# A change to a kernel

A Trainium2 kernel in raw Bass. Each change is traced through the code before it is run; then its result is given, and at the end why.

## The inputs

From the reference program:

~~~python
D_MODEL = 1024
BATCH = 1
SEQ = 1024
DEPTH = 1
CHUNK = 64
GDN_DK = 128
GDN_DV = 128
GDN_HEADS = D_MODEL // GDN_DV
GDN_QK_W = GDN_HEADS * GDN_DK
GDN_V_W = GDN_HEADS * GDN_DV
GDN_CONV = 4
GDN_CONV_W = 2 * GDN_QK_W + GDN_V_W
L2_EPS = 1e-6
RMS_EPS = 1e-6
SWA_HEAD_DIM = 64
SWA_Q_HEADS = D_MODEL // SWA_HEAD_DIM
SWA_KV_HEADS = 2
SWA_GROUP = SWA_Q_HEADS // SWA_KV_HEADS
SWA_Q_W = SWA_Q_HEADS * SWA_HEAD_DIM
SWA_KV_W = SWA_KV_HEADS * SWA_HEAD_DIM
WINDOW = 128
WIN_CHUNKS = WINDOW // CHUNK
N_BUCKETS = 32
MAX_DISTANCE = 128
PROJ_SIZES = (GDN_CONV_W, GDN_V_W, GDN_HEADS, GDN_HEADS, SWA_Q_W, SWA_KV_W, SWA_KV_W, D_MODEL, D_MODEL)
PROJ_WIDTH = sum(PROJ_SIZES)
N_GROUPS = 4
EXPERTS_PER_GROUP = 8
N_EXPERTS = N_GROUPS * EXPERTS_PER_GROUP
TOP_K = 2
EXPERT_FF = D_MODEL // 2
EXPERT_BLOCK = 256
LN_EPS = 1e-5
DEEPNORM_ALPHA = (2 * DEPTH) ** 0.25
DEEPNORM_BETA = (8 * DEPTH) ** -0.25
kernel_name = 'hybrid_gdn_swa_sink_hmoe_deepnorm_block'
~~~

The reference program's inputs, by name, type and shape:

~~~text
x: float32 [1, 1024, 1024]
c: float32 [1, 1024]
ln_in_g: float32 [1024]
ln_in_b: float32 [1024]
rel_bias: float32 [32, 16]
w_ada: float32 [1, 1024, 6144]
b_ada: float32 [1, 6144]
w_in: float32 [1, 1024, 7440]
conv_w: float32 [1, 4, 3072]
a_log: float32 [1, 8]
dt_bias: float32 [1, 8]
gdn_norm_w: float32 [1, 128]
sinks: float32 [1, 16]
w_out: float32 [1, 1024, 1024]
ln1_g: float32 [1, 1024]
ln1_b: float32 [1, 1024]
w_group: float32 [1, 1024, 4]
b_group: float32 [1, 4]
w_router: float32 [1, 1024, 32]
b_router: float32 [1, 32]
w_gate: float32 [1, 32, 1024, 512]
w_up: float32 [1, 32, 1024, 512]
w_down: float32 [1, 32, 512, 1024]
ln2_g: float32 [1, 1024]
ln2_b: float32 [1, 1024]
~~~

## The kernel

This version passes the check below. Parts that the changes do not touch are left out, as marked.

~~~python
from contextlib import ExitStack
import numpy as np
import concourse.bass as bass
from concourse import mybir
F32 = mybir.dt.float32
F16 = mybir.dt.float16
U32 = mybir.dt.uint32
I32 = mybir.dt.int32
ALU = mybir.AluOpType
ACT = mybir.ActivationFunctionType
X = mybir.AxisListType.X
P = 128
D = 1024
T = 1024
KC = D // P
TC = T // P
CHUNK = 64
H = 8
QH = 16
DH = 64
KEYS = 3 * CHUNK
# ... lines 22 to 25 left out
E = 32
FF = 512
NB = 2 * T // P + E
# ... lines 29 to 31 left out
ALPHA = 2.0 ** 0.25
W_SCALE = 64.0
# ... lines 34 to 83 left out
class Steps:
    def __init__(self, eng, sem):
        self.eng, self.sem, self.base, self.n = eng, sem, 0, 0
    def __call__(self, instruction):
        instruction.then_inc(self.sem, 1)
        self.n += 1
    def settle(self):
        self.eng.wait_ge(self.sem, self.base + self.n)
    def loop(self, start, end, per):
        base, n = self.base, self.n
        with self.eng.Fori(start, end) as i:
            self.base = base + n + (i - start) * per
            self.n = 0
            yield i
            assert self.n == per, (self.n, per)
        self.base, self.n = base, n + (end - start) * per
class Memory:
    def __init__(self, nc, ctx):
        self.nc, self.ctx, self.sems = nc, ctx, []
    def sem(self, name):
        self.sems.append(self.nc.alloc_semaphore(name=name))
        return self.sems[-1]
# ... lines 106 to 109 left out
    def sb(self, name, shape, dt=F32, ctx=None):
        return (ctx or self.ctx).enter_context(self.nc.sbuf_tensor(name, shape, dt))
    def const(self, name, rows=P):
# ... lines 113 to 117 left out
def prepare(nc, m, a):
    with ExitStack() as ctx:
# ... lines 120 to 126 left out
        stats = m.sb("ln_stats", [P, TC, 2, 6], ctx=ctx)
        mv = m.sb("ln_mean_var", [P, TC, 2], ctx=ctx)
        rstd = m.sb("ln_rstd", [P, TC], ctx=ctx)
        std = m.sb("ln_std", [P, TC], ctx=ctx)
        eps = m.sb("ln_eps", [P, 1], ctx=ctx)
# ... lines 132 to 135 left out
        u32_ok, hi_ok = m.sem("u_float32_ready"), m.sem("u_high_ready")
# ... lines 137 to 140 left out
        var_ok, std_ok, z_ok, ada_ok = m.sem("var_ready"), m.sem("std_ready"), m.sem("z_ready"), m.sem("ada_ready")
        zt, ut_ok = m.sem("z_transposed"), m.sem("ut_ready")
        dve_p, z_out, ada_out = m.sem("dve_steps_prepare"), m.sem("z_stored"), m.sem("ada_rows_stored")
        ps = m.ps
# ... lines 145 to 151 left out
        block = ctx.enter_context(nc.Block())
# ... lines 153 to 169 left out
        def _(pool):
            for c in range(TC):
                pool.wait_ge(z_ok, c + 1)
                pool.dma_start(z_view[:, c, :], x[:, c, :]).then_inc(z_out, 16)
            for n in range(2 * KC):
                k, cols = n // 2, slice((n % 2) * 512, (n % 2) * 512 + 512)
                pool.wait_ge(hi_ok, n + 1)
                nc.gpsimd.tensor_tensor(m.u[:, 1, k, cols], u32[:, n % 4, :], m.u[:, 0, k, cols], ALU.subtract).then_inc(ut_ok, 1)
            pool.wait_ge(z_out, 16 * TC)
        @block.tensor
        def _(pe):
# ... lines 181 to 198 left out
            def turn(n):
                k, half = n // 2, n % 2
# ... lines 201 to 214 left out
        def _(act):
# ... lines 216 to 223 left out
            def modulate(n):
                k, half = n // 2, n % 2
# ... lines 226 to 230 left out
                nc.scalar.activation(u32[:, n % 4, :], ps[:, 2 + n % 4, :], ACT.Identity,
                                     scale=m.mod[:, 0, k:k + 1], bias=m.mod[:, 1, k:k + 1]).then_inc(u32_ok, 1)
# ... lines 233 to 292 left out
def attention(nc, m, a):
    with ExitStack() as ctx:
# ... lines 295 to 297 left out
        w_in, hi_ok, lo_ok = [m.sem("w_attention_in0"), m.sem("w_attention_in1")], m.sem("w_attention_high"), m.sem("w_attention_low")
# ... lines 299 to 303 left out
        bias = m.sb("bias", [P, QH, KEYS], ctx=ctx)
# ... lines 305 to 317 left out
        zeroed, dve_p, turns = m.sem("attention_zeroed"), m.sem("dve_steps_attention"), m.sem("mask_turns")
        ps, sinks = m.ps, m.small[:, 16:32]
        w = a["w_in"][0].rearrange("(k p) n -> p k n", p=P)
        bias_dram = nc.dram_tensor("bias_scratch", (P, QH, 320), F32, kind="Internal").ap()
        block = ctx.enter_context(nc.Block())
        @block.sync
        def _(sp):
            sp.dma_start(rel[:], a["rel_bias"]).then_inc(rel_in, 16)
            for p in range(5):
                if p >= 2:
                    sp.wait_ge(lo_ok, p - 1)
                sp.dma_start(w_ring[:, p % 2, :, 0:2 * P], w[:, :, QB0 + p * 2 * P:QB0 + (p + 1) * 2 * P]).then_inc(w_in[p % 2], 16)
            sp.dma_start(w_ring[:, 0, :, 2 * P:], w[:, :, BA0:BA0 + 16]).then_inc(w_in[0], 16)
            sp.wait_ge(bias_rows, 1)
            sp.dma_start(bias_dram.rearrange("i h x -> h i x"), rel_rows[:].rearrange("h (o x) -> h o x", o=1).to_broadcast([QH, P, 320])
                         ).then_inc(bias_out, 16)
            sp.wait_ge(bias_out, 16)
            sp.dma_start(bias[:], bass.AP(tensor=bias_dram.tensor, offset=127, ap=[[QH * 320 - 1, P], [320, QH], [1, KEYS]])).then_inc(bias_in, 16)
        @block.tensor
        def _(pe):
            pe.wait_ge(rel_in, 16)
            pe.matmul(ps[0:QH, 7, 0:320], rel[:], m.const("one_hot", BUCKETS), start=True, stop=True).then_inc(bias_mm, 1)
            for n in range(18):
                j, half = n // 2, n % 2
# ... lines 342 to 394 left out
        def _(act):
# ... lines 396 to 403 left out
            for n in range(16):
                j, half = n // 2, n % 2
# ... lines 406 to 408 left out
                nc.scalar.activation(qt[:, j, half * 512:half * 512 + 512], ps[:, n % 4, :], ACT.Identity,
                                     scale=DH ** -0.5 / W_SCALE).then_inc(proj_used, 1)
# ... lines 411 to 435 left out
        def _(dve):
# ... lines 437 to 445 left out
            def split_low(p):
                dve.wait_ge(hi_ok, p + 1)
                if p >= 2:
                    dve.wait_ge(proj_mm, (p - 1) * 4)
                n = WIDE if p == 4 else 2 * P
                nc.vector.scalar_tensor_tensor(w16[:, p % 2, 1, :, 0:n], w_ring[:, p % 2, :, 0:n], W_SCALE, w16[:, p % 2, 0, :, 0:n],
                                               ALU.mult, ALU.subtract).then_inc(lo_ok, 1)
# ... lines 453 to 517 left out
def project(nc, m, a):
    PAIRS, NORMED = 12, 8
    with ExitStack() as ctx:
        w_ring = m.sb("w_qkv_ring", [P, 2, KC, 2 * P], ctx=ctx)
        w16 = m.sb("w_qkv_split", [P, 2, 2, KC, 2 * P], F16, ctx=ctx)
        hi_ok, lo_ok = m.sem("w_qkv_high_ready"), m.sem("w_qkv_low_ready")
        raw = m.sb("conv_in", [P, 2, 4 + T], ctx=ctx)
        acc = m.sb("conv_out", [P, 2, T], ctx=ctx)
        silu = m.sb("qkv_silu", [P, 2, 2, T], ctx=ctx)
# ... lines 527 to 530 left out
        eps = m.sb("norm_eps", [P, 1], ctx=ctx)
        w_in = [m.sem("w_qkv_in0"), m.sem("w_qkv_in1")]
        mm, copied, conv_ok, silu_ok, sq_ok = (m.sem(n) for n in ("qkv_summed", "qkv_copied", "conv_ready", "qkv_silu_ready", "squares_ready"))
        norm_mm, root_ok, unit_ok, zeroed, dve_p = (m.sem(n) for n in ("norms_summed", "norms_ready", "qk_unit_ready", "project_zeroed", "dve_steps_project"))
        stored = [m.sem("qkv_stored0"), m.sem("qkv_stored1")]
        yb_out = m.sem("attention_stored")
        ps = m.ps
        w = a["w_in"][0].rearrange("(k p) n -> p k n", p=P)
        conv = m.vecs[:, VEC_N:].rearrange("p (t n) -> p t n", t=4)
        block = ctx.enter_context(nc.Block())
        @block.sync
        def _(sp):
            def load(p, side):
                sp.dma_start(w_ring[:, side], w[:, :, bass.ds(p * 2 * P, 2 * P)]).then_inc(w_in[side], 16)
            load(0, 0)
            load(1, 1)
            sp.dma_start(m.yb_dram.rearrange("n p t -> p n t"), m.yb[:]).then_inc(yb_out, 16)
            with sp.Fori(1, PAIRS // 2) as i:
                for side in range(2):
                    sp.wait_ge(lo_ok, 2 * i - 1 + side)
                    load(2 * i + side, side)
            sp.wait_ge(yb_out, 16)
# ... lines 553 to 587 left out
        def _(act):
# ... lines 589 to 606 left out
            def roots(p):
# ... lines 608 to 610 left out
                nc.scalar.activation(inv[:].rearrange("p b (h t) -> p (b h) t", h=2), ps[:, 4:8, :], ACT.Sqrt,
                                     bias=eps[:, 0:1]).then_inc(root_ok, 1)
# ... lines 613 to 648 left out
        def _(dve):
# ... lines 650 to 652 left out
            def split_low(p, side):
                dve.wait_ge(hi_ok, p + 1)
                if not isinstance(p, int) or p >= 2:
                    dve.wait_ge(mm, p * 2 - 2)
                nc.vector.scalar_tensor_tensor(w16[:, side, 1], w_ring[:, side], W_SCALE, w16[:, side, 0], ALU.mult, ALU.subtract
                                               ).then_inc(lo_ok, 1)
# ... lines 659 to 689 left out
        def _(pool):
            def store(p, b, source):
                pool.dma_start(m.qkv_dram[bass.ds(p * 2 + b, 1)].rearrange("o p t -> p (o t)"), source).then_inc(stored[b], 16)
# ... lines 693 to 713 left out
def delta_rule(nc, m, a):
    with ExitStack() as ctx:
# ... lines 716 to 731 left out
        S = lambda name: sems[name]
        ps = m.ps
# ... lines 734 to 736 left out
        over = lambda name, k=0: m.const(name)[:, k * P:(k + 1) * P].rearrange("p (o t) -> p o t", o=1).to_broadcast([P, H, P])
        block = ctx.enter_context(nc.Block())
        @block.sync
        def _(sp):
            sp.dma_start(tiles[:], qkv[:, :, 0:P]).then_inc(S("qkv_in"), 16)
            with sp.Fori(1, TC) as c:
                sp.wait_ge(S("tok_mm"), c * 2)
                sp.wait_ge(S("qg_ok"), c)
                sp.dma_start(tiles[:], qkv[:, :, bass.ds(c * P, P)]).then_inc(S("qkv_in"), 16)
# ... lines 746 to 799 left out
                        last = pe.transpose(ps[:, 4 + 2 * i + h // 4, (h % 4) * P:(h % 4 + 1) * P], tiles[:, 16 - 8 * i + h, :], m.const("ident"))
# ... lines 801 to 974 left out
                nc.vector.tensor_tensor(t_[:], cm[:, 0], over("ident"), ALU.add).then_inc(S("t0_ok"), 1)
# ... lines 976 to 1068 left out
def merge(nc, m, a):
    with ExitStack() as ctx:
# ... lines 1071 to 1077 left out
        eps = m.sb("rms_eps", [P, 1], ctx=ctx)
# ... lines 1079 to 1081 left out
        sq_ok, rms_mm, rms_ok, unit_ok, mm, sig_ok, used, merged_ok, dve_p, eps_ok = (m.sem("merge_" + n) for n in (
            "squares", "rms_summed", "rms_ready", "unit_ready", "gates_summed", "sigmoids", "gates_used", "ready", "dve_steps", "eps"))
        turns, hi_ok, lo_ok = m.sem("merge_turns"), m.sem("w_gates_high_ready"), m.sem("w_gates_low_ready")
        ps = m.ps
# ... lines 1086 to 1093 left out
        block = ctx.enter_context(nc.Block())
        @block.sync
        def _(sp):
            def load(n, side):
                for j, first in enumerate((Z0, GA0, GB0)):
                    sp.dma_start(w_ring[:, side, j], w[:, :, bass.ds(n * P + first, P)]).then_inc(w_in[side], 16)
                sp.dma_start(yb[:, side, :], m.yb_dram[bass.ds(n, 1)].rearrange("o p t -> p (o t)")).then_inc(yb_in[side], 16)
# ... lines 1101 to 1184 left out
        def _(dve):
# ... lines 1186 to 1188 left out
            def split_low(i, side):
                dve.wait_ge(hi_ok, 2 * i + side + 1)
                if not isinstance(i, int):
                    dve.wait_ge(mm, i * 6 - 3 + 3 * side)
                nc.vector.scalar_tensor_tensor(w16[:, side, :, 1], w_ring[:, side], W_SCALE, w16[:, side, :, 0], ALU.mult, ALU.subtract
                                               ).then_inc(lo_ok, 1)
            def gated(n, side, i):
# ... lines 1196 to 1203 left out
                dve.wait_ge(used, n + 1)
# ... lines 1205 to 1217 left out
            def split_out_low(q):
                dve.wait_ge(hi_ok, H + q + 1)
                ks = slice(3 * q, min(3 * q + 3, KC))
                nc.vector.scalar_tensor_tensor(m.w_out[:, 1, ks, :], out_piece(q), W_SCALE, m.w_out[:, 0, ks, :], ALU.mult, ALU.subtract
                                               ).then_inc(lo_ok, 1)
# ... lines 1223 to 1233 left out
def mix(nc, m, a):
    with ExitStack() as ctx:
        z = m.sb("z_tile", [P, 2, D], ctx=ctx)
        rows = m.sb("alpha_ln_in_rows", [P, 2, D], ctx=ctx)
        ln1 = m.sb("ln1_rows", [P, 2, D], ctx=ctx)
        second = m.sb("u2_rows_scale_shift", [P, 2, D], ctx=ctx)
        mods = m.sb("gate1_shift2_scale2_rows", [P, 3, D], ctx=ctx)
        part = m.sb("mix_gated", [P, D], ctx=ctx)
        un = m.sb("u2_tile", [P, 2, D], ctx=ctx)
        us = m.sb("u2_tile_split", [P, 2, 2, D], F16, ctx=ctx)
        u2 = m.sb("u2_transposed", [P, 2, KC, P], ctx=ctx)
        stats = m.sb("ln1_stats", [P, 2, 6], ctx=ctx)
        mv = m.sb("ln1_mean_var", [P, 2], ctx=ctx)
        std = m.sb("ln1_std", [P, 1], ctx=ctx)
        rstd = m.sb("ln1_rstd", [P, 1], ctx=ctx)
        eps = m.sb("ln1_eps", [P, 1], ctx=ctx)
        wr = m.sb("w_router", [P, KC, 36], ctx=ctx)
        z_in = [m.sem("mix_z_in0"), m.sem("mix_z_in1")]
# ... lines 1252 to 1259 stand in the diff
        z_view = m.z_dram.rearrange("(c p) d -> p c d", p=P)
        u2_view = m.u2_dram.rearrange("(c p) s d -> p c s d", p=P)
        block = ctx.enter_context(nc.Block())
        @block.sync
        def _(sp):
            sp.dma_start(rows[:, 0, :], a["ln_in_g"].rearrange("(o d) -> o d", o=1).to_broadcast([P, D])).then_inc(rows_in, 16)
            sp.dma_start(rows[:, 1, :], a["ln_in_b"].rearrange("(o d) -> o d", o=1).to_broadcast([P, D])).then_inc(rows_in, 16)
            sp.dma_start(ln1[:, 0, :], a["ln1_g"].to_broadcast([P, D])).then_inc(ln1_in, 16)
            sp.dma_start(ln1[:, 1, :], a["ln1_b"].to_broadcast([P, D])).then_inc(ln1_in, 16)
            for r in range(3):
                sp.dma_start(mods[:, r, :], m.ada_dram[2 + r:3 + r, :].to_broadcast([P, D])).then_inc(ln1_in, 16)
            for c in range(2):
                sp.dma_start(z[:, c, :], z_view[:, c, :]).then_inc(z_in[c], 16)
            sp.dma_start(wr[:, :, 0:GROUPS], a["w_group"][0].rearrange("(k p) n -> p k n", p=P)).then_inc(wr_in, 16)
            sp.dma_start(wr[:, :, GROUPS:], a["w_router"][0].rearrange("(k p) n -> p k n", p=P)).then_inc(wr_in, 16)
            for c in range(TC):
                if c + 2 < TC:
                    sp.wait_ge(z_free, c + 1)
                    sp.dma_start(z[:, c % 2, :], z_view[:, c + 2, :]).then_inc(z_in[c % 2], 16)
                sp.wait_ge(hi_ok, c + 1)
                sp.wait_ge(lo_ok, c + 1)
# ... lines 1281 to 1284 left out
        def _(pe):
            def product(c):
                if c >= 2:
                    pe.wait_ge(used, c - 1)
# ... lines 1289 to 1294 left out
            def turn(c):
                pe.wait_ge(u_ok, c + 1)
# ... lines 1297 to 1316 left out
        def _(act):
            for c in range(TC):
                act.wait_ge(var_ok, c + 1)
                nc.scalar.activation(std[:], mv[:, 1:2], ACT.Sqrt, bias=eps[:, 0:1]).then_inc(std_ok, 1)
                act.wait_ge(u_ok, c + 1)
                if c >= 2:
                    act.wait_ge(stored[c % 2], 16 * (c // 2))
                nc.scalar.activation(us[:, c % 2, 0, :], un[:, c % 2, :], ACT.Identity).then_inc(hi_ok, 1)
                act.wait_ge(zt_mm, c + 1)
# ... lines 1326 to 1348 stand in the diff
            for r in range(2):
# ... lines 1350 to 1363 stand in the diff
                for s in range(2):
                    step(nc.vector.bn_stats(stats[:, s, :], part[:, s * 512:(s + 1) * 512]))
                step.settle()
                nc.vector.bn_aggr(mv[:], stats[:]).then_inc(var_ok, 1)
                dve.wait_ge(std_ok, c + 1)
                step(nc.vector.reciprocal(rstd[:], std[:]))
                step.settle()
                nc.vector.tensor_scalar(m.z1[:, c, :], part[:], mv[:, 0:1], rstd[:, 0:1], ALU.subtract, ALU.mult).then_inc(z1_ok, 1)
                dve.wait_ge(z1_ok, c + 1)
                if c >= 2:
                    dve.wait_ge(zt_mm, c - 1)
                    dve.wait_ge(hi_ok, c - 1)
                step(nc.vector.tensor_tensor(uc, m.z1[:, c, :], second[:, 0, :], ALU.mult))
                step.settle()
# ... lines 1378 to 1383 stand in the diff
def route(nc, m, a):
    with ExitStack() as ctx:
        g4 = m.sb("group_steps", [P, 3, TC, GROUPS], ctx=ctx)
# ... lines 1387 to 1402 left out
        bx = m.sb("block_experts", [P, 2, NB - E], ctx=ctx)
        empty = m.sb("slot_row_or_none", [P, NB], ctx=ctx)
        second = m.sb("slot_second_choice", [P, NB], ctx=ctx)
# ... lines 1406 to 1411 stand in the diff
        gl, el = m.logits[:, :, 0:GROUPS], m.logits[:, :, GROUPS:]
        iota = m.const("iota")
        b3 = lambda ap, n: ap.rearrange("p (c o) -> p c o", o=1).to_broadcast([P, ap.shape[1], n])
        over = lambda ap, n: ap.rearrange("p (o e) -> p o e", o=1).to_broadcast([P, n, ap.shape[1]])
        block = ctx.enter_context(nc.Block())
        @block.sync
        def _(sp):
# ... lines 1419 to 1424 stand in the diff
            pe.matmul(ps[:, 0, 0:TC * E], m.const("before"), e32[:, 5], start=True, stop=False)
            pe.matmul(ps[:, 0, 0:TC * E], m.const("ones"), pre[:, 0:TC, :], start=False, stop=True)
            pe.matmul(ps[:, 1, 0:E], m.const("ones"), pre[:, TC, :], start=True, stop=True).then_inc(rank_mm, 1)
            for n in range(2 * TC):
                pe.wait_ge(pairs, n + 1)
                pe.matmul(ps[:, 2, 0:2 * NB], lhs[:, n % 4, :], rhs[:, n % 4].rearrange("p j b -> p (j b)"),
                          start=(n == 0), stop=(n == 2 * TC - 1)).then_inc(table_mm, 1)
        @block.scalar
        def _(act):
            nc.scalar.activation(m.ident[:], m.const("ident"), ACT.Identity)
            nc.scalar.activation(m.ident16[:], m.const("ident"), ACT.Identity)
            act.wait_ge(gd, 1)
            nc.scalar.activation(g4[:, 2], g4[:, 2], ACT.Exp).then_inc(ex, 1)
            act.wait_ge(sel, 1)
            nc.scalar.activation(v[:, 5], v[:, 4], ACT.Exp).then_inc(ex, 1)
# ... lines 1440 to 1534 left out
def load_piece(m, a, sp, kind, e, q):
    k = 2 if kind == "down" else KC // 2
    sp.dma_start(staged(m, kind, q).rearrange("p (k n) -> p k n", k=k), weight_piece(a, kind, e, q)).then_inc(m.piece_in[kind + str(q)], 16)
def experts(nc, m, a):
    HALF = KC // 2
    with ExitStack() as ctx:
        w16 = m.sb("w_gate_up_split", [P, 2, 2, KC, FF], F16, ctx=ctx)
        wd16 = m.sb("w_down_split", [P, 2, FF // P, D], F16, ctx=ctx)
        idx = m.sb("slot_token_now", [P, 2], U32, ctx=ctx)
        row = m.sb("slot_row_now", [P, 2], U32, ctx=ctx)
        xg = m.sb("gathered", [P, 2, 2, D], F16, ctx=ctx)
        xt = m.sb("gathered_t", [P, 2, 2, KC, P], F16, ctx=ctx)
        sg = m.sb("gate_silu", [P, 2, FF], ctx=ctx)
        hid = m.sb("hidden", [P, 2, FF], ctx=ctx)
# ... lines 1549 to 1558 stand in the diff
        sp_turns, pool_turns = m.sem("moe_sp_turns"), m.sem("moe_pool_turns")
        ps = m.ps
        half16 = lambda b: ps[:, b, :].bitcast(F16)
        TURNS = NB // 2
        LEAST = E // 2
        GU = (2, 4)
        block = ctx.enter_context(nc.Block())
        def split(kind, part, q):
            if kind == "down":
                return wd16[:, part, 2 * q:2 * q + 2, :].rearrange("p k n -> p (k n)")
            return w16[:, KINDS.index(kind), part, q * HALF:(q + 1) * HALF, :].rearrange("p k n -> p (k n)")
        def turns(eng, work):
            for n in range(3):
# ... lines 1572 to 1581 stand in the diff
            t = (s - d) % 2
            return i - (d - s + t) // 2, t
        def exists(i, s, n=0):
            return not isinstance(i, int) or 2 * i + s >= n
        @block.sync
        def _(sp):
            def load(kind, i, s):
                if not exists(i, s):
                    return
                e = sp.value_load(m.blocks[0:1, 0, bass.ds(i * 2 + s, 1)], min_val=0, max_val=E - 1)
                for q in range(2):
                    if exists(i, s, 1):
                        sp.wait_ge(lo_ok[kind + str(q)], i * 2 + s)
                        sp.sem_inc(sp_turns, 1)
                    load_piece(m, a, sp, kind, e, q)
            def work(i):
                for s in range(2):
                    load("down", *back(i, s, 2))
# ... lines 1600 to 1607 stand in the diff
                load("down", j + 1, s)
        @block.gpsimd
        def _(pool):
            def gather(i, s):
                n = i * 2 + s
                if exists(i, s, 2):
                    pool.wait_ge(S("x_turned"), n - 1)
                nc.gpsimd.tensor_copy(idx[:, s:s + 1], m.slot_token[:, bass.ds(n, 1)]).then_inc(S("idx_ready"), 1)
                pool.wait_ge(S("idx_ready"), n + 1)
                pool.sem_inc(pool_turns, 1)
                pool.indirect_dma_start(xg[:, s].rearrange("p h d -> p (h d)"), None, m.u2_dram.rearrange("t h d -> t (h d)"),
                                        bass.IndirectOffsetOnAxis(ap=idx[:, s:s + 1], axis=0), bounds_check=T - 1, oob_is_err=False
                                        ).then_inc(x_in[s], 16)
            def store(i, s):
                if not exists(i, s):
                    return
                n = i * 2 + s
                if exists(i, s, 2):
                    pool.wait_ge(y_stored[s], i * 16)
                nc.gpsimd.tensor_copy(row[:, s:s + 1], m.slot_row[:, bass.ds(n, 1)]).then_inc(S("row_ready"), 1)
                pool.wait_ge(S("row_ready"), n + 1)
                pool.wait_ge(S("y_ready"), n + 1)
# ... lines 1630 to 1662 stand in the diff
            store(j + 1, 1)
            for s in range(2):
# ... lines 1665 to 1667 left out
        def _(pe):
            def turn_x(i, s):
                n = i * 2 + s
                pe.wait_ge(x_in[s], (i + 1) * 16)
                if exists(i, s, 1):
                    pe.wait_ge(S("x_hi"), n)
                    pe.wait_ge(S("x_lo"), n)
# ... lines 1675 to 1678 left out
                last.then_inc(S("x_turned"), 1)
            def product(j, i, s):
                n = i * 2 + s
                if j == 0:
                    pe.wait_ge(S("x_hi"), n + 1)
                    pe.wait_ge(S("x_lo"), n + 1)
                if exists(i, s, 2):
                    pe.wait_ge(S(("hidden_copied", "hidden_summed")[j]), n - 1)
                for q in range(2):
                    pe.wait_ge(lo_ok[KINDS[j] + str(q)], n + 1)
# ... lines 1689 to 1692 left out
                    last.then_inc(used[KINDS[j] + str(q)], 1)
            def turn_h(i, s):
                if not exists(i, s):
                    return
                pe.wait_ge(S("hidden_ready"), i * 2 + s + 1)
# ... lines 1698 to 1702 left out
                last.then_inc(S("hidden_turned"), 1)
            def down(i, s):
# ... lines 1705 to 1707 left out
                pe.wait_ge(S("hidden_copied"), n + 1)
                if exists(i, s, 1):
                    pe.wait_ge(S("y_ready"), n)
# ... lines 1711 to 1718 left out
            def work(i):
                for s in range(2):
                    turn_x(i, s)
                    down(*back(i, s, 2))
                    product(0, i, s)
                    turn_h(*back(i, s, 1))
                    product(1, i, s)
# ... lines 1726 to 1731 left out
        def _(act):
            def split_high(kind, i, s):
# ... lines 1734 to 1736 left out
                for q in "01":
                    act.wait_ge(m.piece_in[kind + q], (n + 1) * 16)
                    if exists(i, s, 1):
                        act.wait_ge(used[kind + q], n)
                    nc.scalar.activation(split(kind, 0, int(q)), staged(m, kind, int(q)), ACT.Identity, scale=W_SCALE).then_inc(hi_ok[kind + q], 1)
            def copy_x(i, s):
                if not exists(i, s):
                    return
                n = i * 2 + s
                act.wait_ge(S("x_turned"), n + 1)
                if exists(i, s, 2):
                    act.wait_ge(used["up1"], n - 1)
                nc.scalar.activation(xt[:, s, 0].rearrange("p k t -> p (k t)"), half16(0), ACT.Identity).then_inc(S("x_hi"), 1)
            def weigh(i, s):
# ... lines 1751 to 1753 left out
                act.wait_ge(used["down1"], n + 1)
                if exists(i, s, 2):
                    act.wait_ge(y_stored[s], i * 16)
                nc.scalar.activation(y[:, s, :].rearrange("p (h n) -> p h n", h=2), ps[:, 6:8, :], ACT.Identity, scale=m.slot_weight[:, bass.ds(n, 1)]
                                     ).then_inc(S("y_ready"), 1)
            def silu(i, s):
# ... lines 1760 to 1762 left out
                act.wait_ge(used["gate1"], n + 1)
                if exists(i, s, 2):
                    act.wait_ge(S("hidden_summed"), n - 1)
                nc.scalar.activation(sg[:, s, :], ps[:, GU[s], :], ACT.Silu, scale=1.0 / W_SCALE).then_inc(S("silu"), 1)
            def hidden_high(i, s):
# ... lines 1768 to 1770 left out
                act.wait_ge(S("hidden_summed"), n + 1)
                if exists(i, s, 2):
                    act.wait_ge(S("hidden_turned"), n - 1)
                nc.scalar.activation(h16[:, s, 0, :], hid[:, s, :], ACT.Identity).then_inc(S("hidden_hi"), 1)
            def copy_hidden(i, s):
                if not exists(i, s):
                    return
                n = i * 2 + s
                act.wait_ge(S("hidden_turned"), n + 1)
                if exists(i, s, 2):
                    act.wait_ge(used["down1"], n - 1)
# ... lines 1782 to 1798 stand in the diff
            copy_hidden(j + 1, 0)
            hidden_high(j + 1, 1)
            split_high("down", j + 1, 1)
            weigh(j + 1, 0)
            copy_hidden(j + 1, 1)
# ... lines 1804 to 1813 stand in the diff
            def copy_x(i, s):
                if not exists(i, s):
                    return
                n = i * 2 + s
                dve.wait_ge(S("x_turned"), n + 1)
                if exists(i, s, 2):
                    dve.wait_ge(used["up1"], n - 1)
                nc.vector.tensor_copy(xt[:, s, 1].rearrange("p k t -> p (k t)"), half16(1)).then_inc(S("x_lo"), 1)
            def hidden(i, s):
                if not exists(i, s):
                    return
                n = i * 2 + s
                dve.wait_ge(S("silu"), n + 1)
# ... lines 1827 to 1938 stand in the diff
                if c >= 1:
                    scalars(c - 1)
                if c >= 2:
                    scale(c - 2)
            scale(TC - 1)
def build(nc, a, out):
    with ExitStack() as ctx:
        m = Memory(nc, ctx)
        m.ps = ctx.enter_context(nc.psum_tensor("ps", [P, 8, 512], F32))
        m.ident = m.sb("identity", [P, P])
        m.ident16 = m.sb("identity_float16", [P, P], F16)
        m.u = m.sb("u_transposed", [P, 2, KC, T], F16)
        m.blocks = m.sb("block_table", [1, 3, NB], I32)
# ... lines 1952 to 1954 left out
        m.qkv_dram = nc.dram_tensor("qkv_scratch", (24, P, T), F32, kind="Internal").ap()
        m.yb_dram = nc.dram_tensor("attention_scratch", (KC, P, T), F32, kind="Internal").ap()
        m.ada_dram = nc.dram_tensor("ada_scratch", (6, D), F32, kind="Internal").ap()
# ... lines 1958 to 1963 stand in the diff
            m.vecs = m.sb("vector_columns", [P, VEC_N + 96], ctx=mid)
            m.small = m.sb("small_rows", [P, 72], ctx=mid)
# ... lines 1966 to 1968 left out
            with ExitStack() as early:
                prepare(nc, m, a)
                m.ba = m.sb("beta_and_decay_logits", [P, TC, 16], ctx=early)
                with ExitStack() as yb_ctx:
# ... lines 1973 to 1977 left out
                m.reuse_sems()
                m.w_out = m.sb("w_out_split", [P, 2, KC, D], F16, ctx=early)
# ... lines 1980 to 1985 stand in the diff
        m.reuse_sems()
        experts(nc, m, a)
        late.close()
        combine(nc, m, a, out)
ARGS = ["x", "w_ada", "w_in", "w_out", "w_gate", "w_up", "w_down", "rel_bias", "w_group", "w_router",
        "ln_in_g", "ln_in_b", "ln1_g", "ln1_b", "ln2_g", "ln2_b"]
# ... lines 1992 to 2009 left out
~~~

## The check

Each version is built for the chip and then run in the instruction-level simulator with its race detector on. The run must end, and the outputs must be finite and agree with the reference within bounds. A version can fail by a data race, a semaphore race, a deadlock, NaN or inf, wrong values, a read of memory that it has not written, or a refusal by the build. The simulator fills memory that was never written with NaN and refuses most reads of bytes that still belong to an earlier tile. The race detector takes semaphore waits and drains, with what follows from them, as order. Queue order serves between TensorE's matmuls and transposes, except in the row-tile case below; on another engine it does not order a compute instruction's write after an earlier compute instruction's read, whatever the distance. It also counts as data races, when nothing orders them, two engines on one PSUM bank and 32-partition quadrant, reads included; two matmuls from different row tiles of one tiling mode into one bank and quadrant; and two Pool instructions in which different Q7 cores both read or both write the same 16 partitions, the cores being counted from each operand's start partition. A wait on an engine's compute instruction covers its earlier compute instructions. Most reads of SBUF or PSUM bytes last written under another tensor's name are refused, padding included.

## Change 1, to the kernel above

~~~diff
--- before.py
+++ after.py
@@ -1252,8 +1252,8 @@
         rows_in, wr_in, mm, used, var_ok, std_ok, z1_ok, zt_mm, u2_ok, log_mm, dve_p, alpha_ok = (m.sem("mix_" + n) for n in (
             "rows_in", "w_router_in", "summed", "used", "var_ready", "std_ready", "z1_ready", "u2_turned", "u2_turned_copied", "logits_summed",
             "dve_steps", "logits_ready"))
-        ln1_in, rows_ok, za_ok, z_free, u_ok, hi_ok, lo_ok, pool_p = (m.sem("mix_" + n) for n in (
-            "ln1_rows_in", "rows_scaled", "z_scaled", "z_used", "u2_ready", "u2_high_ready", "u2_low_ready", "pool_steps"))
+        ln1_in, z_free, u_ok, hi_ok, lo_ok = (m.sem("mix_" + n) for n in (
+            "ln1_rows_in", "z_used", "u2_ready", "u2_high_ready", "u2_low_ready"))
         stored = [m.sem("mix_u2_stored0"), m.sem("mix_u2_stored1")]
         ps = m.ps
         merged = m.o[:].rearrange("p h t -> p (h t)").bitcast(F16).rearrange("p (h s t) -> p h s t", h=H, s=2)
@@ -1326,23 +1326,12 @@
                 if c >= 2:
                     act.wait_ge(log_mm, c - 1)
                 nc.scalar.activation(u2[:, c % 2].rearrange("p (h k) t -> p h (k t)", h=2), ps[:, 4:6, :], ACT.Identity).then_inc(u2_ok, 1)
-        @block.gpsimd
-        def _(pool):
-            step = Steps(pool, pool_p)
-            def scaled(c):
-                pool.wait_ge(z_in[c % 2], 16 * (c // 2 + 1))
-                step(nc.gpsimd.tensor_tensor(z[:, c % 2, :], z[:, c % 2, :], rows[:, 0, :], ALU.mult))
-                step.settle()
-                nc.gpsimd.tensor_tensor(z[:, c % 2, :], z[:, c % 2, :], rows[:, 1, :], ALU.add).then_inc(za_ok, 1)
-            pool.wait_ge(rows_ok, 1)
-            for c in range(TC):
-                scaled(c)
         @block.vector
         def _(dve):
             step = Steps(dve, dve_p)
             step(nc.vector.memset(eps[:], LN_EPS))
             dve.wait_ge(rows_in, 32)
-            nc.vector.tensor_scalar(rows[:], rows[:], ALPHA, None, ALU.mult).then_inc(rows_ok, 1)
+            step(nc.vector.tensor_scalar(rows[:], rows[:], ALPHA, None, ALU.mult))
             dve.wait_ge(ln1_in, 80)
             step(nc.vector.tensor_scalar(mods[:, 2, :], mods[:, 2, :], 1.0, None, ALU.add))
             step.settle()
@@ -1350,14 +1339,23 @@
                 step(nc.vector.tensor_tensor(second[:, r, :], ln1[:, r, :], mods[:, 2, :], ALU.mult))
             step.settle()
             step(nc.vector.tensor_tensor(second[:, 1, :], second[:, 1, :], mods[:, 1, :], ALU.add))
+            step(nc.vector.tensor_scalar(ln1[:], ln1[:], ALPHA, None, ALU.mult))
             step.settle()
+            def scaled(c):
+                zc = z[:, c % 2, :]
+                dve.wait_ge(z_in[c % 2], 16 * (c // 2 + 1))
+                step(nc.vector.tensor_tensor(zc, zc, rows[:, 0, :], ALU.mult))
+                step.settle()
+                step(nc.vector.tensor_tensor(zc, zc, rows[:, 1, :], ALU.add))
+                step.settle()
             for c in range(TC):
                 zc, uc = z[:, c % 2, :], un[:, c % 2, :]
+                if c == 0:
+                    scaled(c)
                 dve.wait_ge(mm, c + 1)
                 nc.vector.scalar_tensor_tensor(part[:].rearrange("p (h t) -> p h t", h=2), ps[:, 2 * (c % 2):2 * (c % 2) + 2, :], 1.0 / W_SCALE,
                                                mods[:, 0, :].rearrange("p (h t) -> p h t", h=2), ALU.mult, ALU.mult).then_inc(used, 1)
                 dve.wait_ge(used, c + 1)
-                dve.wait_ge(za_ok, c + 1)
                 step(nc.vector.tensor_tensor(part[:], zc, part[:], ALU.add))
                 step.settle()
                 dve.sem_inc(z_free, 1)
@@ -1378,6 +1376,11 @@
                 nc.vector.tensor_tensor(uc, uc, second[:, 1, :], ALU.add).then_inc(u_ok, 1)
                 dve.wait_ge(hi_ok, c + 1)
                 nc.vector.tensor_tensor(us[:, c % 2, 1, :], uc, us[:, c % 2, 0, :], ALU.subtract).then_inc(lo_ok, 1)
+                step(nc.vector.tensor_tensor(m.z1[:, c, :], m.z1[:, c, :], ln1[:, 0, :], ALU.mult))
+                step.settle()
+                step(nc.vector.tensor_tensor(m.z1[:, c, :], m.z1[:, c, :], ln1[:, 1, :], ALU.add))
+                if c + 1 < TC:
+                    scaled(c + 1)
             dve.wait_ge(log_mm, TC)
             nc.vector.tensor_tensor(m.logits[:], ps[:, 6, 0:TC * 36].rearrange("p (c n) -> p c n", c=TC),
                                     m.small[:, 32:68].rearrange("p (o n) -> p o n", o=1).to_broadcast([P, TC, 36]), ALU.add).then_inc(alpha_ok, 1)
@@ -1406,6 +1409,7 @@
         turns_used = m.sb("turns_in_use", [1, 1], ctx=ctx)
         lhs = m.sb("slot_one_hot", [P, 4, P], ctx=ctx)
         rhs = m.sb("block_one_hot", [P, 4, 2, NB], ctx=ctx)
+        tail_in = m.sem("tail_rows_in")
         gd, sel, ok, rank_mm, table_mm, pairs, dve_p, ex = (m.sem("route_" + n) for n in (
             "group_difference", "difference", "ok", "ranks_summed", "tables_summed", "pairs", "dve_steps", "exps"))
         ps = m.ps
@@ -1419,6 +1423,10 @@
             for kind in KINDS[0:2]:
                 for q in range(2):
                     load_piece(m, a, sp, kind, 0, q)
+            sp.dma_start(m.tail_rows[:, 0, :], a["ln2_g"].to_broadcast([P, D])).then_inc(tail_in, 16)
+            sp.dma_start(m.tail_rows[:, 1, :], a["ln2_b"].to_broadcast([P, D])).then_inc(tail_in, 16)
+            sp.dma_start(m.tail_rows[:, 2, :], m.ada_dram[5:6, :].to_broadcast([P, D])).then_inc(tail_in, 16)
+            sp.wait_ge(tail_in, 48)
         @block.tensor
         def _(pe):
             pe.wait_ge(ok, 1)
@@ -1549,10 +1557,8 @@
         h16 = m.sb("hidden_split", [P, 2, 2, FF], F16, ctx=ctx)
         ht = m.sb("hidden_t", [P, 2, 2, FF // P, P], F16, ctx=ctx)
         y = m.sb("block_output", [P, 2, D], ctx=ctx)
-        ln1 = m.sb("alpha_ln1_rows", [P, 2, D], ctx=ctx)
         hi_ok, lo_ok, used = ({n: m.sem(f"moe_{n}_{what}") for n in PIECES} for what in ("high", "low", "used"))
-        names = ("cleared idx_ready row_ready x_turned x_hi x_lo silu hidden_summed hidden_hi hidden_ready hidden_turned hidden_copied y_ready "
-                 "ln1_in residual").split()
+        names = ("cleared idx_ready row_ready x_turned x_hi x_lo silu hidden_summed hidden_hi hidden_ready hidden_turned hidden_copied y_ready").split()
         sems = {n: m.sem(f"moe_{n}") for n in names}
         S = lambda n: sems[n]
         y_stored, x_in = [m.sem("moe_y_stored0"), m.sem("moe_y_stored1")], [m.sem("moe_x_in0"), m.sem("moe_x_in1")]
@@ -1572,10 +1578,13 @@
                 work(n)
             with eng.Fori(3, LEAST) as i:
                 work(i)
-            with eng.Fori(LEAST, TURNS) as i:
-                go = eng.value_load(m.blocks[0:1, 1, bass.ds(i * 2, 1)], min_val=0, max_val=1)
+            def more(i):
+                go = eng.value_load(m.blocks[0:1, 1, i * 2:i * 2 + 1], min_val=0, max_val=1)
                 with eng.If(go > 0):
                     work(i)
+                    if i + 1 < TURNS:
+                        more(i + 1)
+            more(LEAST)
         def before_last(eng):
             return eng.value_load(m.blocks[0:1, 2, 1:2], min_val=LEAST - 2, max_val=TURNS - 2)
         def back(i, s, d):
@@ -1600,8 +1609,6 @@
                     if exists(i, s, 1):
                         load("gate", i, s)
                         load("up", i, s)
-            sp.dma_start(ln1[:, 0, :], a["ln1_g"].to_broadcast([P, D])).then_inc(S("ln1_in"), 16)
-            sp.dma_start(ln1[:, 1, :], a["ln1_b"].to_broadcast([P, D])).then_inc(S("ln1_in"), 16)
             turns(sp, work)
             j = before_last(sp)
             for s in range(2):
@@ -1630,33 +1637,12 @@
                 pool.sem_inc(pool_turns, 1)
                 pool.indirect_dma_start(m.y_dram, bass.IndirectOffsetOnAxis(ap=row[:, s:s + 1], axis=0), y[:, s, :], None,
                                         bounds_check=2 * T - 1, oob_is_err=False).then_inc(y_stored[s], 16)
-            def residual(i):
-                width = D // LEAST
-                cols = bass.ds(i * width, width)
-                if isinstance(i, int) and i == 0:
-                    pool.wait_ge(S("ln1_in"), 32)
-                    nc.gpsimd.tensor_scalar(ln1[:], ln1[:], ALPHA, None, ALU.mult).then_inc(S("residual"), 1)
-                    pool.wait_ge(S("residual"), 1)
-                over = lambda r: ln1[:, r, cols].rearrange("p (o w) -> p o w", o=1).to_broadcast([P, TC, width])
-                nc.gpsimd.tensor_tensor(m.z1[:, :, cols], m.z1[:, :, cols], over(0), ALU.mult).then_inc(S("residual"), 1)
-                pool.wait_ge(S("residual"), i * 2 + 2)
-                nc.gpsimd.tensor_tensor(m.z1[:, :, cols], m.z1[:, :, cols], over(1), ALU.add).then_inc(S("residual"), 1)
             def work(i):
                 for s in range(2):
                     gather(i, s)
                     store(*back(i, s, 3))
-            def static(i):
-                work(i)
-                residual(i)
             pool.wait_ge(S("cleared"), 1)
-            for n in range(3):
-                static(n)
-            with pool.Fori(3, LEAST) as i:
-                static(i)
-            with pool.Fori(LEAST, TURNS) as i:
-                go = pool.value_load(m.blocks[0:1, 1, bass.ds(i * 2, 1)], min_val=0, max_val=1)
-                with pool.If(go > 0):
-                    work(i)
+            turns(pool, work)
             j = before_last(pool)
             store(j, 1)
             store(j + 1, 0)
@@ -1782,17 +1768,16 @@
                 nc.scalar.activation(ht[:, s].rearrange("p h k t -> p (h k t)"), half16(GU[s]), ACT.Identity).then_inc(S("hidden_copied"), 1)
             def work(i):
                 for s in range(2):
-                    copy_x(*back(i, s, 1))
                     split_high("down", *back(i, s, 2))
                     weigh(*back(i, s, 3))
                     split_high("gate", i, s)
                     silu(*back(i, s, 1))
                     copy_hidden(*back(i, s, 2))
                     split_high("up", i, s)
+                    copy_x(i, s)
                     hidden_high(*back(i, s, 1))
             turns(act, work)
             j = before_last(act)
-            copy_x(j + 1, 1)
             split_high("down", j + 1, 0)
             weigh(j, 1)
             silu(j + 1, 1)
@@ -1804,10 +1789,10 @@
             weigh(j + 1, 1)
         @block.vector
         def _(dve):
-            def split_low(kind, i, s):
+            def split_low(kind, i, s, parts="01"):
                 if not exists(i, s):
                     return
-                for q in "01":
+                for q in parts:
                     dve.wait_ge(hi_ok[kind + q], i * 2 + s + 1)
                     nc.vector.scalar_tensor_tensor(split(kind, 1, int(q)), staged(m, kind, int(q)), W_SCALE, split(kind, 0, int(q)),
                                                    ALU.mult, ALU.subtract).then_inc(lo_ok[kind + q], 1)
@@ -1827,112 +1812,116 @@
                 dve.wait_ge(used["up1"], n + 1)
                 nc.vector.scalar_tensor_tensor(hid[:, s, :], ps[:, GU[s] + 1, :], 1.0 / W_SCALE, sg[:, s, :], ALU.mult, ALU.mult
                                                ).then_inc(S("hidden_summed"), 1)
-                dve.wait_ge(S("hidden_hi"), n + 1)
+            def hidden_low(i, s):
+                if not exists(i, s):
+                    return
+                dve.wait_ge(S("hidden_hi"), i * 2 + s + 1)
                 nc.vector.tensor_tensor(h16[:, s, 1, :], hid[:, s, :], h16[:, s, 0, :], ALU.subtract).then_inc(S("hidden_ready"), 1)
             def work(i):
                 for s in range(2):
-                    copy_x(*back(i, s, 1))
                     split_low("down", *back(i, s, 2))
                     split_low("gate", i, s)
-                    split_low("up", i, s)
+                    split_low("up", i, s, "0")
                     hidden(*back(i, s, 1))
+                    copy_x(i, s)
+                    split_low("up", i, s, "1")
+                    hidden_low(*back(i, s, 1))
             nc.vector.memset(xg[:], 0.0).then_inc(S("cleared"), 1)
             turns(dve, work)
             j = before_last(dve)
-            copy_x(j + 1, 1)
             split_low("down", j + 1, 0)
             hidden(j + 1, 1)
+            hidden_low(j + 1, 1)
             split_low("down", j + 1, 1)
 def combine(nc, m, a, out):
     RING = 4
     with ExitStack() as ctx:
         ys = m.sb("slot_rows", [P, RING, 2, D], ctx=ctx)
-        rows = m.sb("ln2_gate2_rows", [P, 3, D], ctx=ctx)
-        res = m.sb("output_tile", [P, 2, D], ctx=ctx)
-        stats = m.sb("ln2_stats", [P, 2, 6], ctx=ctx)
-        mv = m.sb("ln2_mean_var", [P, TC, 2], ctx=ctx)
+        rows = m.tail_rows
+        res = m.sb("output_tile", [P, 3, D], ctx=ctx)
+        square = m.sb("ln2_squares", [P, 2, D], ctx=ctx)
+        gated = m.sb("choices_gated", [P, 2, D], ctx=ctx)
+        tot = m.sb("ln2_sums", [P, 2, TC], ctx=ctx)
+        mean = m.sb("ln2_minus_mean", [P, TC], ctx=ctx)
         std = m.sb("ln2_std", [P, TC], ctx=ctx)
         rstd = m.sb("ln2_rstd", [P, TC], ctx=ctx)
         shift = m.sb("ln2_minus_mean_rstd", [P, TC], ctx=ctx)
         eps = m.sb("ln2_eps", [P, 1], ctx=ctx)
-        rows_in, var_ok, std_ok, shift_ok, unit_ok, scaled_ok, used, dve_p = (m.sem("combine_" + n) for n in (
-            "rows_in", "var_ready", "std_ready", "shift_ready", "unit_ready", "scaled", "rows_used", "dve_steps"))
+        mean_ok, std_ok, shift_ok, unit_ok, scaled_ok, added, used, dve_p, act_p = (m.sem("combine_" + n) for n in (
+            "mean_ready", "std_ready", "shift_ready", "unit_ready", "scaled", "choices_added", "rows_used", "dve_steps", "act_steps"))
         y_in = [m.sem(f"combine_y_in{s}") for s in range(RING)]
         res_ok = m.sem("combine_result_ready")
-        out_done = [m.sem("combine_stored0"), m.sem("combine_stored1")]
+        out_done = [m.sem(f"combine_stored{s}") for s in range(3)]
+        ps = m.ps
         out_view = out[0].rearrange("(c p) d -> p c d", p=P)
         y_view = m.y_dram.rearrange("(k c p) d -> p c k d", k=2, p=P)
         block = ctx.enter_context(nc.Block())
         @block.sync
         def _(sp):
-            def load(c):
+            for c in range(TC):
+                if c >= RING:
+                    sp.wait_ge(added, c - RING + 1)
                 sp.dma_start(ys[:, c % RING], y_view[:, c]).then_inc(y_in[c % RING], 16)
-            load(0)
-            sp.dma_start(rows[:, 2, :], m.ada_dram[5:6, :].to_broadcast([P, D])).then_inc(rows_in, 16)
-            for c in range(1, RING):
-                load(c)
-            sp.dma_start(rows[:, 0, :], a["ln2_g"].to_broadcast([P, D])).then_inc(rows_in, 16)
-            sp.dma_start(rows[:, 1, :], a["ln2_b"].to_broadcast([P, D])).then_inc(rows_in, 16)
-            for c in range(RING, TC):
-                sp.wait_ge(used, c - RING + 1)
-                load(c)
+        @block.tensor
+        def _(pe):
+            for c in range(TC):
+                pe.wait_ge(y_in[c % RING], 16 * (c // RING + 1))
+                if c >= 4:
+                    pe.wait_ge(used, c - 3)
+                for half in range(2):
+                    for k in range(2):
+                        last = pe.matmul(ps[:, 2 * (c % 4) + half, :], m.ident[:], ys[:, c % RING, k, half * 512:half * 512 + 512],
+                                         start=(k == 0), stop=(k == 1))
+                last.then_inc(added, 1)
         @block.gpsimd
         def _(pool):
             for c in range(TC):
-                pool.wait_ge(scaled_ok, c + 1)
-                nc.gpsimd.tensor_tensor(res[:, c % 2, :], res[:, c % 2, :], rows[:, 1, :], ALU.add).then_inc(res_ok, 1)
+                pool.wait_ge(res_ok, c + 1)
+                pool.dma_start(out_view[:, c, :], res[:, c % 3, :]).then_inc(out_done[c % 3], 16)
+            for s in range(3):
+                pool.wait_ge(out_done[s], 16 * len(range(s, TC, 3)))
         @block.scalar
         def _(act):
+            def moments(c):
+                act.wait_ge(mean_ok, c + 1)
+                nc.scalar.activation(square[:, c % 2, :], m.z1[:, c, :], ACT.Square, bias=mean[:, c:c + 1], accum_out=tot[:, 1, c:c + 1]).then_inc(act_p, 1)
+                act.wait_ge(act_p, c + 1)
+                nc.scalar.activation(std[:, c:c + 1], tot[:, 1, c:c + 1], ACT.Sqrt, scale=1.0 / D, bias=eps[:, 0:1]).then_inc(std_ok, 1)
             def unit(c):
                 act.wait_ge(shift_ok, c + 1)
-                if c >= 2:
-                    act.wait_ge(out_done[c % 2], 16 * (c // 2))
-                nc.scalar.activation(res[:, c % 2, :], m.z1[:, c, :], ACT.Identity, scale=rstd[:, c:c + 1], bias=shift[:, c:c + 1]
+                if c >= 3:
+                    act.wait_ge(out_done[c % 3], 16 * (c // 3))
+                nc.scalar.activation(res[:, c % 3, :], m.z1[:, c, :], ACT.Identity, scale=rstd[:, c:c + 1], bias=shift[:, c:c + 1]
                                      ).then_inc(unit_ok, 1)
-            def store(c):
-                act.wait_ge(res_ok, c + 1)
-                act.dma_start(out_view[:, c, :], res[:, c % 2, :]).then_inc(out_done[c % 2], 16)
             for c in range(TC):
-                act.wait_ge(var_ok, c + 1)
-                nc.scalar.activation(std[:, c:c + 1], mv[:, c, 1:2], ACT.Sqrt, bias=eps[:, 0:1]).then_inc(std_ok, 1)
-                if c >= 2:
-                    store(c - 2)
+                moments(c)
                 if c >= 1:
                     unit(c - 1)
-            store(TC - 2)
             unit(TC - 1)
-            store(TC - 1)
-            for s in range(2):
-                act.wait_ge(out_done[s], 16 * TC // 2)
         @block.vector
         def _(dve):
             step = Steps(dve, dve_p)
             step(nc.vector.memset(eps[:], LN_EPS))
             step.settle()
             def sums(c):
-                zc, yc = m.z1[:, c, :], ys[:, c % RING, 0, :]
-                dve.wait_ge(y_in[c % RING], 16 * (c // RING + 1))
-                step(nc.vector.tensor_tensor(yc, yc, ys[:, c % RING, 1, :], ALU.add))
-                step.settle()
-                if c == 0:
-                    dve.wait_ge(rows_in, 48)
-                step(nc.vector.tensor_tensor(yc, yc, rows[:, 2, :], ALU.mult))
-                step.settle()
-                nc.vector.tensor_tensor(zc, zc, yc, ALU.add).then_inc(used, 1)
+                zc, yc = m.z1[:, c, :], gated[:, c % 2, :]
+                dve.wait_ge(added, c + 1)
+                nc.vector.tensor_tensor(yc.rearrange("p (h n) -> p h n", h=2), ps[:, 2 * (c % 4):2 * (c % 4) + 2, :],
+                                        rows[:, 2, :].rearrange("p (h n) -> p h n", h=2), ALU.mult).then_inc(used, 1)
                 dve.wait_ge(used, c + 1)
-                for s in range(2):
-                    step(nc.vector.bn_stats(stats[:, s, :], zc[:, s * 512:(s + 1) * 512]))
-                step.settle()
-                nc.vector.bn_aggr(mv[:, c, :], stats[:]).then_inc(var_ok, 1)
-                dve.wait_ge(var_ok, c + 1)
+                step(nc.vector.scalar_tensor_tensor(zc, yc, 1.0, zc, ALU.mult, ALU.add, accum_out=tot[:, 0, c:c + 1]))
+                step.settle()
+                nc.vector.tensor_scalar(mean[:, c:c + 1], tot[:, 0, c:c + 1], -1.0 / D, None, ALU.mult).then_inc(mean_ok, 1)
             def scalars(c):
                 dve.wait_ge(std_ok, c + 1)
                 step(nc.vector.reciprocal(rstd[:, c:c + 1], std[:, c:c + 1]))
                 step.settle()
-                nc.vector.scalar_tensor_tensor(shift[:, c:c + 1], mv[:, c, 0:1], -1.0, rstd[:, c:c + 1], ALU.mult, ALU.mult).then_inc(shift_ok, 1)
+                nc.vector.tensor_tensor(shift[:, c:c + 1], mean[:, c:c + 1], rstd[:, c:c + 1], ALU.mult).then_inc(shift_ok, 1)
             def scale(c):
                 dve.wait_ge(unit_ok, c + 1)
-                nc.vector.tensor_tensor(res[:, c % 2, :], res[:, c % 2, :], rows[:, 0, :], ALU.mult).then_inc(scaled_ok, 1)
+                step(nc.vector.tensor_tensor(res[:, c % 3, :], res[:, c % 3, :], rows[:, 0, :], ALU.mult))
+                step.settle()
+                nc.vector.tensor_tensor(res[:, c % 3, :], res[:, c % 3, :], rows[:, 1, :], ALU.add).then_inc(res_ok, 1)
             for c in range(TC + 1):
                 if c < TC:
                     sums(c)
@@ -1958,6 +1947,7 @@
         m.z_dram = nc.dram_tensor("z_scratch", (T, D), F32, kind="Internal").ap()
         m.u2_dram = nc.dram_tensor("u2_scratch", (T, 2, D), F16, kind="Internal").ap()
         m.y_dram = nc.dram_tensor("slots_scratch", (2 * T, D), F32, kind="Internal").ap()
+        tail = ctx.enter_context(ExitStack())
         late = ctx.enter_context(ExitStack())
         with ExitStack() as mid:
             m.table = m.sb("table", [P, CONST_W], ctx=mid)
@@ -1980,6 +1970,7 @@
                 merge(nc, m, a)
                 m.z1 = m.u[:].rearrange("p s k t -> p (s k t)").bitcast(F32).rearrange("p (k t) -> p k t", k=KC)
                 mix(nc, m, a)
+            m.tail_rows = tail.enter_context(nc.sbuf_tensor("ln2_gate2_rows", [P, 3, D], F32, side="right"))
             m.stage = late.enter_context(nc.sbuf_tensor("w_staged", [P, 6, 2048], F32, side="right"))
             m.piece_in = {n: nc.alloc_semaphore(name=f"moe_{n}_in") for n in PIECES}
             route(nc, m, a)
~~~

### Trace

1. Hunks in order.
   - `mix` semaphores: drops `rows_ok`, `za_ok`, `pool_p`.
   - `mix` Pool block: removed. The ALPHA scaling of `rows` becomes a step, and `scaled(c)` runs on Vector over `z`.
   - `mix`: `ln1` scaled by ALPHA before the loop; in the loop `m.z1` multiplied and added in place, `scaled(c + 1)` at the end.
   - `route`: `tail_in`, three DMAs into `m.tail_rows`.
   - `experts`: `ln1`, `ln1_in`, `residual` removed. `turns` nests Ifs for turns 16..23, and Pool uses it.
   - `experts` work: `copy_x` moves to its own step. `hidden` is split, and `split_low("up")` is cut in two.
   - `combine`: PE sums choices in PSUM banks 0..7. Sums come by `accum_out`, `res` has three slots, Pool stores.
   - `build`: `tail` stack and right-side `tail_rows`.

2. `mix` setup. Is `rows` scaled before it is read? The DMA wait is `rows_in` 32, the scaling is a step, and two `step.settle()` calls follow before `scaled(0)`. `ln1` is read by the two `second` products, settled, then scaled as a step and settled. `second` therefore holds the unscaled gain, as before. This closes.

3. `mix` loop, c=0. `scaled(0)` waits `z_in[0]` 16, multiplies, settles, adds, settles. `part` then adds `zc`, settles, and `z_free` becomes 1. SP reloads slot 0 with tile 2 only after that. At the end of c=0, `scaled(1)` waits `z_in[1]` 16, loaded up front. At the end of c=1, `scaled(2)` waits `z_in[0]` 32, which SP issued in its iteration 0 before waiting on `hi_ok`. For c=7 SP's load was issued at iteration 5, which needs only `z_free` 6 and stores of tiles up to 4. No cycle arises.

4. `m.z1[:, c]` changed in place: does a reader remain? `uc` reads it in a step that is settled before the second add. The multiply comes after this, is settled, and the add is another step, covered by the settle in `scaled(c + 1)`. At c=7 the block's end stands before later readers. The value is ALPHA·(z1·g+b), what `residual` made. PE lines between 1297 and 1316 are left out; `turn` waits `u_ok`, the semaphore of `un`, not of `z1`.

5. `tail_rows`: who writes, and under which name? Three DMAs write `ln2_gate2_rows` in `route`, `sp.wait_ge(tail_in, 48)` takes the full count of all three, and `combine` reads through `rows = m.tail_rows`. `m.ada_dram` row 5 is the row read before. On the right side `tail_rows` is entered first, `w_staged` second; `late.close()` frees the latter while `tail` lives on. Order of release is last in, first out.

6. Space in `experts`: growth is 12−8=4 KiB. Printed buffers: 32 (`u`) +32+16+8+8+4+4+4+4+8+48+12 = 180 KiB plus small tables, below about 208 KiB.

7. Nested turns: `more(16)` loads index 32, `more(23)` index 46, under 48. If the flag is 0 at some turn, later turns are skipped; the old loop tested each. The flags start a tail that `before_last` describes by one number, so they must be a prefix. All five engines read one table, so counts agree. With integer `i`, `exists` is true and `back(16, 0, 3)` gives (14, 1), as needed. Eight levels of `value_load` and If, with six more loads per turn on SP, use more registers; how these are freed is not printed.

8. `copy_x` at step n. PE: `turn_x(n)` waits `x_hi` n and `x_lo` n, then `product(0)` waits both at n+1. Can Scalar reach `copy_x(n)`? Before it come `split_high("down")` of n−2 and `weigh(n−3)` (both need PE's `down(n−3)`, step n−1), `split_high("gate")` (needs `used` gate n, product 0 of n−1), `silu(n−1)`, `copy_hidden(n−2)` (needs `turn_h(n−2)`, PE step n−1), and `split_high("up")` (product 1 of n−1). All precede PE's `product(0, n)`. Vector before `copy_x(n)` needs `hi_ok` of up0, and `hidden(n−1)` needs `used["up1"]` n and `silu` n. These too are available. n=0: `back` gives −1 and is skipped; `turn_x(0)` waits only the gather.

9. After that, `turn_h(n−1)` needs `hidden_ready` n. Vector needs `hi_ok` of up1 and `hidden_hi` n; Scalar gives the latter after `hidden_summed` n, which Vector posts earlier in its step. SP's load of `up` n needs `lo_ok` n, from step n−1. No ring closes.

10. Split `hidden`: does `hidden(n−1)` overwrite `hid[s]` while Vector's own `hidden_low(n−3)` may read? Queue order does not serve. It waits `used["up1"]` n, posted by PE's `product(1, n−1)`, after `turn_h(n−2)` waited `hidden_ready` n−1. That covers the read. `h16` low is guarded through `hidden_hi`, since Scalar waited `hidden_turned`. `xt[s]` is rewritten after `used["up1"]` n−1, the last product on the slot.

11. Epilogue: every `copy_x` now happens in work, so its removal matches. Vector runs `hidden(j+1,1)` and then its low part; Scalar has `silu(j+1,1)` before and `hidden_high(j+1,1)` after `copy_hidden(j+1,0)`. Part of PE's tail is left out.

12. `combine` PE. The identity was written in `route` by Scalar under its name. Tile 0 uses banks 0,1; tile 3 banks 6,7; tile 4 banks 0,1 after `used` 1. Each output is 512 columns, one bank; k=0 clears, k=1 adds. Vector reads after `added`, and PE is then on another pair. `ys` slot 0 reloads after `added` 1; `y_in[0]` then waits 32. No later load is in flight on that semaphore early.

13. Vector `sums`: one PSUM input and one SBUF input, legal. `gated[c % 2]` was read two tiles before by a settled step. `accum_out` writes `tot[:, 0, c]`, settled before `mean` = −sum/D. The Trainium skill (VectorE page, held instructions) speaks of an accumulator output as a second instruction; which reduction the builder sets is not printed, the last op here being add.

14. Scalar `moments`: Square of z−mean, accumulated, `act_p` waited at c+1, then Sqrt(sum/D+eps). `eps` was settled before `mean_ok`. `shift` = (−mean)·rstd has the right sign.

15. Stores: `res` slot 0 for c=3 waits `out_done[0]` 16, c=6 waits 32. Pool's end waits 48, 48, 32 for 3, 3, 2 stores. Scalar at iteration c, `unit(c−1)` needs the store of c−4, made from Vector iteration c−2. `scale(c)` settles its multiply before the add. `scaled_ok` is idle.

16. Weighing. Slots, banks and counts close. The riskiest new access is `hidden` overwriting `hid[s]` behind `hidden_low`; `dve.wait_ge(used["up1"], n + 1)` closes it by way of PE's `hidden_ready` wait. Left over are the builder's registers under deep nesting and the `accum_out` meaning. The forecast is a pass.

Verdict before the run: it passes the check (chance of passing: 80 in 100).

### Result

The version passed the check. It also gave the right result on a Trainium2 chip.

## Why change 1 passed

A near version failed with a data race:

~~~text
RaceCondition: Single-core race (core 0)
WRITE(slot_rows) without proper synchronization with prior op WRITE(slot_rows) that updates combine_y_in0 to 32, but this WRITE only waited on combine_y_in0 >= 16 since its last clear or decrement (114 increments before that are not counted). The prior op is SDMA packets on HWDGE queue of SP (qSPDynamicHW) engines 0,1,2,3,4,5,6,7,8,9,10,11,12,13,14,15 (#331 on engine 0).
[cut]
~~~

From that version to this one:

~~~diff
--- before.py
+++ after.py
@@ -1841,4 +1841,5 @@
         res = m.sb("output_tile", [P, 3, D], ctx=ctx)
         square = m.sb("ln2_squares", [P, 2, D], ctx=ctx)
+        gated = m.sb("choices_gated", [P, 2, D], ctx=ctx)
         tot = m.sb("ln2_sums", [P, 2, TC], ctx=ctx)
         mean = m.sb("ln2_minus_mean", [P, TC], ctx=ctx)
@@ -1904,5 +1905,5 @@
             step.settle()
             def sums(c):
-                zc, yc = m.z1[:, c, :], ys[:, c % RING, 0, :]
+                zc, yc = m.z1[:, c, :], gated[:, c % 2, :]
                 dve.wait_ge(added, c + 1)
                 nc.vector.tensor_tensor(yc.rearrange("p (h n) -> p h n", h=2), ps[:, 2 * (c % 4):2 * (c % 4) + 2, :],
~~~

The easiest place to break is the freeing of `ys`. SP reloads a slot after `sp.wait_ge(added, c - RING + 1)`, and `added` is posted by PE's last matmul of the tile, so it covers only PE's reads. Vector waits for that same count before it works on the tile. Any Vector access to `ys` would therefore stand beside the reload, with no wait between them.

The kernel holds because `yc` is `gated[:, c % 2, :]`. Vector reads PSUM and writes `gated`, and never touches `ys`.

The near version had `yc` as `ys[:, c % RING, 0, :]`. Its message names two writes of `slot_rows`. The prior one is an SP DMA that raises `combine_y_in0` to 32, which is tile 4 into slot 0. The unordered WRITE had waited only for 16. The message does not name it; likely it is Vector's multiply of tile 0, which inherits 16 through PE's wait and `added`.

The rule comes from the code and the message: a semaphore that alone frees a buffer must follow every access to it. In the kernel before the change Vector also wrote `ys`, but SP waited on `used`, posted by the last Vector instruction that read the slot.

The trace in hindsight. The forecast was right. Steps 12 and 13 come nearest: one gives the reload "after `added` 1", the other the reuse of `gated`. Neither says that Vector has left `ys`, so the real risk closes only by implication, and step 16 ranks `hid[s]` first.

Step 2 is false in "two `step.settle()` calls follow". Three stand before `scaled(0)`: after the `mods` step, after the two `second` products, and after the `ln1` scaling. The order it claims still holds.

Steps 4, 7, 11 and 13 leaned on left-out lines or on unprinted builder behaviour. The result settles the registers under nested Ifs and the reduction of `accum_out`: the build accepted the kernel and the values agreed.

To carry over. When a change moves the release of a ring slot to another engine's semaphore, list every engine that still reads or writes the slot, and check that each one's last access comes before that increment or is covered by another wait.
